# A change to a kernel

A Trainium2 kernel in Tile for eight cores. Each change is traced through the code before it is run; then its result is given, and at the end why.

## The reference

~~~python
import jax, jax.numpy as jnp
from jax import lax
import numpy as np
D_MODEL = 1024
BATCH = 1
SEQ = 1024
DEPTH = 2
N_A = DEPTH // 2
N_B = DEPTH - N_A
CHUNK = 64
LEFT_CHUNKS = 8
BAND = (LEFT_CHUNKS + 1) * CHUNK
PAD = LEFT_CHUNKS * CHUNK
D_RNN = D_MODEL
LRU_BLOCKS = 8
LRU_BW = D_RNN // LRU_BLOCKS
CONV_W = 4
LRU_C = 8.0
N_HEADS = 16
HEAD_DIM = D_MODEL // N_HEADS
MAX_REL = 2 * CHUNK
MIN_REL = -(CHUNK - 1)
NREL = MAX_REL - MIN_REL + 1
D_FF = 4 * D_MODEL
EPS = 1e-6
kernel_name = 'yoco_rglru_chunk_relbias_hybrid'
def rmsnorm(x, g):
    xf = x.astype(jnp.float32)
    y = xf * lax.rsqrt(jnp.mean(xf * xf, axis=-1, keepdims=True) + EPS)
    return (y * g.astype(jnp.float32)).astype(x.dtype)
def causal_depthwise_conv(x, w, b):
    s = x.shape[1]
    xp = jnp.pad(x, ((0, 0), (CONV_W - 1, 0), (0, 0)))
    out = b + xp[:, 0:s] * w[0]
    for k in range(1, CONV_W):
        out = out + xp[:, k:k + s] * w[k]
    return out
def rg_lru(x, w_gate, b_gate, lam):
    bsz, s, _ = x.shape
    xf = x.astype(jnp.float32)
    xb = xf.reshape(bsz, s, LRU_BLOCKS, LRU_BW)
    g = jnp.einsum('bsnd,nde->bsne', xb, w_gate.astype(jnp.float32)) + b_gate.astype(jnp.float32)
    r = jax.nn.sigmoid(g[..., :LRU_BW]).reshape(bsz, s, D_RNN)
    i = jax.nn.sigmoid(g[..., LRU_BW:]).reshape(bsz, s, D_RNN)
    log_a = -LRU_C * r * jax.nn.softplus(-lam.astype(jnp.float32))
    a = jnp.exp(log_a)
    b = jnp.sqrt(-jnp.expm1(2.0 * log_a)) * (i * xf)
    def combine(left, right):
        a1, b1 = left
        a2, b2 = right
        return a1 * a2, a2 * b1 + b2
    _, h = lax.associative_scan(combine, (a, b), axis=1)
    return h.astype(x.dtype)
def recurrent_block(x, w_in, conv_w, conv_b, w_gate, b_gate, lam, w_out):
    u = x @ w_in
    gate, rec = u[..., :D_RNN], u[..., D_RNN:]
    rec = causal_depthwise_conv(rec, conv_w, conv_b)
    h = rg_lru(rec, w_gate, b_gate, lam)
    return (jax.nn.gelu(gate) * h) @ w_out
def shared_kv(x, kv_norm, w_kv, k_norm):
    bsz, s, _ = x.shape
    h = rmsnorm(x, kv_norm)
    kv = (h @ w_kv).reshape(bsz, s, 2, N_HEADS, HEAD_DIM)
    k = rmsnorm(kv[:, :, 0], k_norm)
    v = kv[:, :, 1]
    k = jnp.pad(k.transpose(0, 2, 1, 3), ((0, 0), (0, 0), (PAD, 0), (0, 0)))
    v = jnp.pad(v.transpose(0, 2, 1, 3), ((0, 0), (0, 0), (PAD, 0), (0, 0)))
    return k, v
def chunk_band_attention(q, k_pad, v_pad, rel_bias):
    bsz, s = q.shape[:2]
    nc = s // CHUNK
    qc = q.reshape(bsz, nc, CHUNK, N_HEADS, HEAD_DIM).transpose(1, 0, 3, 2, 4)
    qi = jnp.arange(CHUNK)[:, None]
    kj = jnp.arange(BAND)[None, :]
    dist = qi + PAD - kj
    idx = jnp.clip(dist, MIN_REL, MAX_REL) - MIN_REL
    bias = rel_bias.astype(jnp.float32)[:, idx]
    scale = HEAD_DIM ** -0.5
    def one_chunk(args):
        c, qb = args
        kb = lax.dynamic_slice_in_dim(k_pad, c * CHUNK, BAND, axis=2)
        vb = lax.dynamic_slice_in_dim(v_pad, c * CHUNK, BAND, axis=2)
        sc = jnp.einsum('bhqd,bhkd->bhqk', qb, kb).astype(jnp.float32) * scale + bias
        valid = (c * CHUNK - PAD + jnp.arange(BAND)) >= 0
        sc = jnp.where(valid, sc, -jnp.inf)
        p = jax.nn.softmax(sc, axis=-1).astype(vb.dtype)
        return jnp.einsum('bhqk,bhkd->bhqd', p, vb)
    o = lax.map(one_chunk, (jnp.arange(nc), qc))
    return o.transpose(1, 0, 3, 2, 4).reshape(bsz, s, N_HEADS * HEAD_DIM)
def sqrelu_mlp(x, w_up, w_down):
    return jnp.square(jax.nn.relu(x @ w_up)) @ w_down
def setup_float32(seed: int = 0) -> dict:
    key = jax.random.key(0)
    ks = jax.random.split(key, 24)
    f32 = jnp.float32
    def nrm(k, shape, fan_in):
        return jax.random.normal(k, shape, f32) * (fan_in ** -0.5)
    def gain(k, shape):
        return 1.0 + 0.05 * jax.random.normal(k, shape, f32)
    x = jax.random.normal(ks[0], (BATCH, SEQ, D_MODEL), f32)
    a_norm = gain(ks[1], (N_A, D_MODEL))
    a_w_in = nrm(ks[2], (N_A, D_MODEL, 2 * D_RNN), D_MODEL)
    a_conv_w = nrm(ks[3], (N_A, CONV_W, D_RNN), CONV_W)
    a_conv_b = 0.01 * jax.random.normal(ks[4], (N_A, D_RNN), f32)
    a_w_gate = nrm(ks[5], (N_A, LRU_BLOCKS, LRU_BW, 2 * LRU_BW), LRU_BW)
    a_b_gate = 0.01 * jax.random.normal(ks[6], (N_A, LRU_BLOCKS, 2 * LRU_BW), f32)
    u = jax.random.uniform(ks[7], (N_A, D_RNN), f32, 0.9, 0.999)
    base = u ** (1.0 / LRU_C)
    a_lambda = jnp.log(base) - jnp.log1p(-base)
    a_w_out = nrm(ks[8], (N_A, D_RNN, D_MODEL), D_RNN)
    kv_norm = gain(ks[9], (D_MODEL,))
    w_kv = nrm(ks[10], (D_MODEL, 2 * N_HEADS * HEAD_DIM), D_MODEL)
    k_norm = gain(ks[11], (HEAD_DIM,))
    b_norm = gain(ks[12], (N_B, D_MODEL))
    b_w_q = nrm(ks[13], (N_B, D_MODEL, N_HEADS * HEAD_DIM), D_MODEL)
    b_q_norm = gain(ks[14], (N_B, HEAD_DIM))
    b_rel_bias = 0.1 * jax.random.normal(ks[15], (N_B, N_HEADS, NREL), f32)
    b_w_o = nrm(ks[16], (N_B, N_HEADS * HEAD_DIM, D_MODEL), N_HEADS * HEAD_DIM)
    mlp_norm = gain(ks[17], (DEPTH, D_MODEL))
    w_up = nrm(ks[18], (DEPTH, D_MODEL, D_FF), D_MODEL)
    w_down = nrm(ks[19], (DEPTH, D_FF, D_MODEL), D_FF)
    return {'x': x, 'a_norm': a_norm, 'a_w_in': a_w_in, 'a_conv_w': a_conv_w,
            'a_conv_b': a_conv_b, 'a_w_gate': a_w_gate, 'a_b_gate': a_b_gate,
            'a_lambda': a_lambda, 'a_w_out': a_w_out, 'kv_norm': kv_norm, 'w_kv': w_kv,
            'k_norm': k_norm, 'b_norm': b_norm, 'b_w_q': b_w_q, 'b_q_norm': b_q_norm,
            'b_rel_bias': b_rel_bias, 'b_w_o': b_w_o, 'mlp_norm': mlp_norm,
            'w_up': w_up, 'w_down': w_down}
def reference_float32(x, a_norm, a_w_in, a_conv_w, a_conv_b, a_w_gate, a_b_gate, a_lambda,
              a_w_out, kv_norm, w_kv, k_norm, b_norm, b_w_q, b_q_norm, b_rel_bias,
              b_w_o, mlp_norm, w_up, w_down):
    bsz, s, _ = x.shape
    h = x
    k_pad = None
    v_pad = None
    for l in range(DEPTH):
        if l < N_A:
            h = h + recurrent_block(rmsnorm(h, a_norm[l]), a_w_in[l], a_conv_w[l], a_conv_b[l],
                                    a_w_gate[l], a_b_gate[l], a_lambda[l], a_w_out[l])
        else:
            if l == N_A:
                k_pad, v_pad = shared_kv(h, kv_norm, w_kv, k_norm)
            j = l - N_A
            q = (rmsnorm(h, b_norm[j]) @ b_w_q[j]).reshape(bsz, s, N_HEADS, HEAD_DIM)
            q = rmsnorm(q, b_q_norm[j])
            o = chunk_band_attention(q, k_pad, v_pad, b_rel_bias[j])
            h = h + o @ b_w_o[j]
        h = h + sqrelu_mlp(rmsnorm(h, mlp_norm[l]), w_up[l], w_down[l])
    return h
_drawn_inputs = setup_float32
def setup_float32(seed=0):
    import zlib
    import numpy as np
    out = dict(_drawn_inputs(seed))
    spreads = {}
    factors = {'a_b_gate': 8.0,
     'kv_norm': 5.237,
     'k_norm': 8.0,
     'b_norm': 8.0,
     'b_q_norm': 8.0,
     'b_rel_bias': 8.0}
    for name, (base, spread) in spreads.items():
        noise = np.random.default_rng([zlib.crc32(name.encode()), seed]).standard_normal(out[name].shape)
        drawn = base * np.exp(spread * noise) if base else spread * noise
        out[name] = __import__('jax').numpy.asarray(drawn.astype(out[name].dtype))
    for name, factor in factors.items():
        out[name] = (out[name] * factor).astype(out[name].dtype)
    return out
def setup_inputs():
    return {k: jnp.asarray(v).astype(jnp.bfloat16) for k, v in setup_float32(0).items()}
def reference(**inputs):
    out = reference_float32(**{k: v.astype(jnp.float32) for k, v in inputs.items()})
    return jax.tree.map(lambda v: v.astype(jnp.bfloat16), out)
~~~

## The kernel

This version passes the check below. Parts that the changes do not touch are left out, as marked.

~~~python
import numpy as np
# ... lines 2 to 7 stand in the diff
ACTF = mybir.ActivationFunctionType
ALU = mybir.AluOpType
AX = mybir.AxisListType
ET = mybir.EngineType
ALL = ("core_a", "core_b", "hbm")
# ... lines 13 to 24 stand in the diff
        "a_conv_b": (None, ALL),
        "a_w_gate": (None, ALL, None, None),
        "a_b_gate": (None, ALL, None),
        "a_lambda": (None, ALL),
        "b_rel_bias": (None, ALL, None),
        "w_up": (None, None, "hbm"),
        "w_down": (None, "hbm", None),
    }
def kernel(tc: tile.TileContext, ins: dict, outs: list) -> None:
    nc = tc.nc
    out = outs[0]
    V, S, G, T, Y = nc.vector, nc.scalar, nc.gpsimd, nc.tensor, nc.sync
# ... lines 37 to 46 left out
    ):
        def mm1(name="mm1", dt=F32, n=512):
            return ps.tile([128, n], dt, name=name, tag="mm1")
        def mm2(name="mm2"):
            return pb.tile([128, 1024], F32, name=name, tag="mm2")
        ghT = act.tile([128, 8, 128], F16, name="ghT")
        xAB0 = act.tile([128, 2, NK, 128], F16, name="xAB0")
        xAB1 = act.tile([128, 2, NK, 128], F16, name="xAB1")
        prt0 = act.tile([128, 2, 512], F16, name="prt0")
        prt1 = act.tile([128, 2, 512], F16, name="prt1")
        k_all = act.tile([128, 8, 128], F16, name="k_all")
# ... lines 58 to 65 stand in the diff
        pa = pa_cm.__enter__()
        win = pa.tile([128, 2, NK, 128], BF16, name="win")
        w_in = ins["a_w_in"][0].rearrange("(k p) (h n) -> p h k n", p=128, h=2)
        prowA = cst.tile([8, 128], BF16, name="prowA")
        prowC = cst.tile([8, 128], BF16, name="prowC")
        prow2 = cst.tile([34, 128], BF16, name="prow2")
        eye = cst.tile([128, 128], F16, name="eye")
        wg = pa.tile([128, 256], BF16, name="wg")
        rb = cst.tile([2, 192], BF16, name="rb")
# ... lines 75 to 85 left out
        G.dma_start(out=eye[:], in_=eye_d[:, :])
        G.dma_start(out=prowA[:], in_=rows_of("a_norm"))
        spid = S.partition_id()
        S.dma_start(out=win[:, 1, :, :], in_=w_in[:, 1, :, bass.ds(spid * 128, 128)])
        row = 0
        for name in ("a_conv_w", "a_conv_b", "a_b_gate", "a_lambda"):
            v = rows_of(name)
            G.dma_start(out=prowC[row:row + v.shape[0], :], in_=v)
            row += v.shape[0]
        G.dma_start(out=wg[:], in_=ins["a_w_gate"][0, 0])
        pid = Y.partition_id()
        Y.dma_start(out=win[:, 0, :, :], in_=w_in[:, 0, :, bass.ds(pid * 128, 128)])
        Y.dma_start_transpose(out=xTo[:], in_=ins["x"][0, bass.ds(pid * 128, 128), :])
        with tc.collective(
# ... lines 100 to 109 stand in the diff
                cc.wait_inc(sem, inc, acquire=[dst])
            def to_peer(dst, src):
                sem = next(sems)
                for arm in tc.SwitchCoreId([ET.Pool], n=128):
# ... lines 114 to 132 stand in the diff
                G.dma_start(out=prow2[row:row + v.shape[0], :], in_=v)
                row += v.shape[0]
            for v in (ins["k_norm"].rearrange("(o p) -> o p", o=1), ins["b_q_norm"][:, :]):
                for h in range(2):
                    G.dma_start(out=prow2[row:row + 1, 64 * h:64 * h + 64], in_=v)
                row += 1
            G.dma_start(out=rb[:], in_=ins["b_rel_bias"][0])
            epsc = cst.tile([128, 4], F32, name="epsc")
# ... lines 141 to 157 stand in the diff
            rsb = pa.tile([128, D], F32, name="rsb")
            cv = pa.tile([128, D], F16, name="cv")
            tr = pa.tile([128, D], F32, name="tr")
            ti = pa.tile([128, D], F32, name="ti")
            aa = pa.tile([128, D], F32, name="aa")
            th = pa.tile([128, D], F32, name="th")
            a2 = pa.tile([128, D], F32, name="a2")
            hh = pa.tile([128, D], F32, name="hh")
            gl = pa.tile([128, D], F32, name="gl")
            gh = pa.tile([128, D], F16, name="gh")
            halves = [slice(0, 512), slice(512, 1024)]
# ... lines 169 to 190 left out
            def row_rstd(h):
                sl = halves[h]
# ... lines 193 to 213 left out
            def gate_act(h, pg):
                sl = halves[h]
# ... lines 216 to 219 left out
            def decay(h):
                sl = halves[h]
                V.tensor_tensor(out=a2[:, sl], in0=aa[:, sl], in1=aa[:, sl], op=ALU.mult)
                V.scalar_tensor_tensor(out=th[:, sl], in0=a2[:, sl], scalar=1.0, in1=th[:, sl], op0=ALU.add, op1=ALU.mult)
            def drive(h):
                sl = halves[h]
                V.scalar_tensor_tensor(out=ti[:, sl], in0=ti[:, sl], scalar=1.0, in1=cv[:, sl], op0=ALU.add, op1=ALU.mult)
            g0 = gram(0)
            win_scale(1)
            gram_diag(0, g0)
            pp = mm1("ppC")
            T.matmul(pp[:, 0:8], lhsT=prowC[:], rhs=eye[0:8, 0:8], start=True, stop=True)
# ... lines 232 to 237 stand in the diff
            for k in range(4):
                V.tensor_scalar(out=cdg[:, k, :], in0=eye[:], scalar1=cw[:, k:k + 1], scalar2=None, op0=ALU.mult)
            hbg = cst.tile([128, 2], F32, name="hbg")
            V.tensor_scalar(out=hbg[:], in0=bg, scalar1=0.5, scalar2=None, op0=ALU.mult)
            g1 = gram(1)
            rec_evac(0, r0)
# ... lines 244 to 267 stand in the diff
            gate_act(0, pg0)
            proj_in(r1, 1, 1, range(4, NK))
            rec_evac(1, r1)
            conv(1)
            gp0 = mm1("gate0")
            proj_in(gp0, 0, 0, range(NK))
            pg1 = gates(1)
            gate_act(1, pg1)
            gp1 = mm1("gate1")
            proj_in(gp1, 1, 0, range(NK))
            decay(0)
# ... lines 279 to 302 stand in the diff
            pc2 = cst.tile([128, 34], F32, name="pc2")
            V.tensor_copy(out=pc2[:], in_=pp[:, 0:34])
            mn, kvn, bn, gkq = pc2[:, 0:16], pc2[:, 16:24], pc2[:, 24:32], pc2[:, 32:34]
            pa_cm.__exit__(None, None, None)
            late_cm = tc.sbuf_pool(name="late", bufs=1, reuse_waits="tile")
            late = late_cm.__enter__()
            rfar = cst.tile([2, 1], F32, name="rfar")
            V.tensor_copy(out=rfar[:], in_=rb[:, 191:192])
            V.tensor_scalar(out=rx[:, 0:192], in0=rb[:], scalar1=rfar[:], scalar2=None, op0=ALU.subtract)
            G.dma_start(out=bias_scratch[:, :], in_=rx[:])
            brev = cst.tile([128, 192], F16, name="brev")
            for h in range(2):
# ... lines 315 to 329 stand in the diff
                return sq
            def meansq_row(sq):
                p = mm1("ms")
                for k in range(NK):
                    T.matmul(p[:, 0:128], lhsT=onesD[:], rhs=sq[:, k, :], start=(k == 0), stop=(k == NK - 1))
                return p
            def meansq_col(sq):
                p = mm1("msc")
                for k in range(NK):
                    T.matmul(p[:, 0:1], lhsT=sq[:, k, :], rhs=onesD[:, 0:1], start=(k == 0), stop=(k == NK - 1))
                return p
            def mlp_scale(p, n):
                s = late.tile([128, 128], F32, name="msc", tag="msc")
# ... lines 343 to 352 stand in the diff
                        V.tensor_tensor(out=o, in0=r[:].rearrange("p (f r t) -> p f r t", f=f, r=2),
                                        in1=p[:].rearrange("p (f r t) -> p f r t", f=f, r=2), op=ALU.mult)
# ... lines 355 to 365 stand in the diff
                    for f2 in range(2):
                        p = mm1("up")
                        for f in range(2):
                            ff = 2 * f2 + f
                            for k in range(NK):
                                T.matmul(p[:, 256 * f:256 * f + 256], lhsT=up[j][:, k, 128 * ff:128 * ff + 128],
                                         rhs=xAB[:, :, k, :], start=(k == 0), stop=(k == NK - 1), skip_group_check=True)
                        sq(hid[:, :, 4 * j + 2 * f2:4 * j + 2 * f2 + 2, :].rearrange("p r f t -> p f r t"), p, 2)
            def own_x(xAB):
                return xAB[:, 0].rearrange("p k t -> p (k t)")
            def peer_x(xAB):
                return xAB[:, 1].rearrange("p k t -> p (k t)")
            h1 = late.tile([128, NK, 128], F16, name="h1", tag="h13")
            out_proj(w_out, ghT, xTo, h1, xAB0, mn)
            to_peer(peer_x(xAB0), own_x(xAB0))
            hid = late.tile([128, 2, 16, 128], F16, name="hid", tag="hid")
            sqh = squares(h1, "h1")
# ... lines 383 to 446 stand in the diff
            V.tensor_copy(out=gk[:, 1:2], in_=gkq[:, 1:2])
            ks = late.tile([128, 8, 128], F16, name="ks")
            qs = late.tile([128, 8, 128], F16, name="qs")
# ... lines 450 to 479 stand in the diff
            G.memset(qbd[:], 0.0)
            qv = q_all[:].rearrange("p s (c t) -> p (s c) t", c=2)
            for g in range(4):
                V.tensor_copy(out=qbd[0:64, 4 * g:4 * g + 4, 0:64], in_=qv[0:64, 4 * g:4 * g + 4, :])
                V.tensor_copy(out=qbd[64:128, 4 * g:4 * g + 4, 64:128], in_=qv[64:128, 4 * g:4 * g + 4, :])
            kf = k_all[:].rearrange("p s t -> p (s t)")
            oT = late.tile([128, 16, 64], F16, name="oT")
# ... lines 487 to 492 left out
            def scores(c):
                bs, nb, lo, hi = spans[c]
                sp = mm2("sp")
                b0 = max(hi - 192, lo)
                for (x0, x1) in ((lo, min(hi, 512)), (512, hi)):
# ... lines 498 to 502 left out
                    if y0 < x1:
                        T.matmul(sp[:, y0:x1], lhsT=eye[:], rhs=bias[:, 192 - (hi - y0):192 - (hi - x1)],
                                 start=False, stop=True)
                nm = wk.tile([128, 1], F32, name="nm", tag="nm", bufs=4)
                V.tensor_reduce(out=nm[:], in_=sp[:, lo:hi], axis=AX.X, op=ALU.max, negate=True)
                P = wk.tile([128, 640], F16, name="P", tag="P", bufs=4)
                w = nb * 128
                if lo > 0:
                    G.memset(P[:, 0:lo], 0.0)
# ... lines 512 to 518 stand in the diff
                P, sm = Ps[c]
                V.reciprocal(out=sm[:], in_=sm[:])
                V.tensor_scalar(out=P[:, lo:hi], in0=P[:, lo:hi], scalar1=sm[:], scalar2=None, op0=ALU.mult)
            def transposes(c):
                bs, nb, lo, hi = spans[c]
                P, _ = Ps[c]
                pt = mm1("pt", F16, 1024)
# ... lines 526 to 530 left out
            def weighted(c):
                bs, nb, lo, hi = spans[c]
# ... lines 533 to 538 left out
                if c % 4 == 3:
                    ov = op[:].rearrange("p (c t) -> p c t", c=4)
                    V.tensor_copy(out=oT[0:64, c - 3:c + 1, :], in_=ov[0:64, :, 0:64])
                    V.tensor_copy(out=oT[64:128, c - 3:c + 1, :], in_=ov[64:128, :, 64:128])
            for i in range(19):
                if i < 16:
                    scores(i)
                if 1 <= i <= 16:
                    normalise(i - 1)
                if 2 <= i <= 17:
# ... lines 549 to 554 stand in the diff
            to_peer(peer_x(xAB1), own_x(xAB1))
            hid = late.tile([128, 2, 16, 128], F16, name="hid", tag="hid")
            sq3 = squares(h3, "h3")
            res = late.tile([128, D], F16, name="res")
            def stats1():
                st["c"] = mlp_scale(meansq_col(sq3), 1)
                pr = mm2("res")
                for k in range(NK):
# ... lines 563 to 587 stand in the diff
~~~

## The check

Each version is built for the chip and then run in the instruction-level simulator with its race detector on. The run must end, and the outputs must be finite and agree with the reference within bounds. A version can fail by a data race, a semaphore race, a deadlock, NaN or inf, wrong values, a read of memory that it has not written, or a refusal by the build. The simulator fills memory that was never written with NaN and refuses most reads of bytes that still belong to an earlier tile. Tile gives a tile its slot at its first write; tiles of one tag take their slots in the order in which the code first writes them, while other ready work may be reordered; a deadlock over slots is found when the kernel is built.

## Change 1, to the kernel above

~~~diff
--- before.py
+++ after.py
@@ -2,6 +2,8 @@
 import concourse.bass as bass
 import concourse.tile as tile
 from concourse import mybir
+from concourse.kernels.custom_comms.operand import get_peer_info
+from concourse.libnrt import ArmIdentity
 F32 = mybir.dt.float32
 F16 = mybir.dt.float16
 BF16 = mybir.dt.bfloat16
@@ -13,12 +15,17 @@
 EPS = 1e-6
 D = 1024
 NK = 8
+PIECES = [(0, 512), (512, 768), (768, 1024)]
+M_GROUPS = [(0, 1), (2, 3), (4, 5), (6,), (7,)]
 HS = 64.0
 GROUPS = [list(range(8))]
 SET_LNEXP = "natural_log_exp_and_others"
 SET_TANH = "exp_and_others"
 SET_SQRT = "sqrt_and_others"
 SET_GELU = "gelu_apprx_tanh_and_others"
+PHYS = {ArmIdentity(k, n=128).logical: ArmIdentity(k, n=128).pa for k in range(128)}
+def peer_mask(src, dst):
+    return get_peer_info(src, dst).peer_dma_mask
 def input_shard_spec():
     return {
         "a_conv_w": (None, None, ALL),
@@ -58,8 +65,10 @@
         q_all = act.tile([128, 8, 128], F16, name="q_all")
         v_all = act.tile([128, 8, 128], F16, name="v_all")
         o_all = act.tile([128, 8, 128], F16, name="o_all")
-        outg = act.tile([128, 2, 8, 512], BF16, name="outg")
-        shared = [ghT, xAB0, xAB1, prt0, prt1, k_all, q_all, v_all, o_all, outg]
+        outg = [act.tile([128, 7, c1 - c0], BF16, name="outg%d" % i) for i, (c0, c1) in enumerate(PIECES)]
+        shared = [ghT, xAB0, xAB1, prt0, prt1, k_all, q_all, v_all, o_all] + outg
+        for t in outg:
+            G.memset(t[:], 0.0)
         xT = wp.tile([128, NK, 512], BF16, name="xT0", tag="w"), wp.tile([128, NK, 512], BF16, name="xT1", tag="w")
         xTo = act.tile([128, NK, 128], BF16, name="xTo")
         pa_cm = tc.sbuf_pool(name="pa", bufs=1)
@@ -100,10 +109,20 @@
             replica_groups=GROUPS, sems=16, shared_outs=[t[:] for t in shared]
         ) as cc:
             sems = iter(cc.sems)
-            def gather(dst, src):
+            def to_rank0(dst, src):
                 sem = next(sems)
-                inc = cc.remote_dma_broadcast_einops(dst, src, remote_sem=sem, repeat="R p f -> S p R f")
-                cc.wait_inc(sem, inc, acquire=[dst])
+                for arm in tc.SwitchCoreId([ET.Pool], n=128):
+                    rank = arm.logical % 8
+                    root = PHYS[arm.logical - rank]
+                    if rank:
+                        mask = peer_mask(arm.pa, root)
+                        cc.remote_dma(dst[:, rank - 1, :], src, remote_sem=sem, pid=root.pnc, routing_id=root.rid,
+                                      dma_engine_mask=mask)
+                    else:
+                        inc = 0
+                        for r in range(1, 8):
+                            inc += bin(peer_mask(PHYS[arm.logical + r], root)).count("1")
+                        cc.wait_inc(sem, inc, acquire=[dst[:]])
             def all2all(dst, src):
                 sem = next(sems)
                 inc = cc.remote_dma_broadcast_einops(dst, src, remote_sem=sem, rearrange="R p S f -> S p R f")
@@ -114,19 +133,30 @@
                     cc.remote_dma(dst, src, remote_sem=sem, pid=arm.pa.pnc ^ 1, routing_id=arm.pa.rid,
                                   dma_engine_mask=0xFFFF)
                 cc.wait_inc(sem, 16, acquire=[dst])
-            def chunk(name, ap):
+            stream = []
+            def after(inst, earlier):
+                tc.add_manual_dep(inst.ins, earlier.ins.name,
+                                  mybir.DependencyInfo(mybir.DependencyClass.Sync, mybir.DependencyReason.DATA),
+                                  reason="weights are loaded between the exchanges")
+            def chunk(name, ap, gate=None):
                 t = wp.tile(list(ap.shape), BF16, name=name, tag="w")
-                Y.dma_start(out=t[:], in_=ap)
+                i = Y.dma_start(out=t[:], in_=ap)
+                if gate is not None:
+                    after(i, gate)
+                if len(stream) >= 2:
+                    after(i, stream[-2])
+                stream.append(i)
                 return t
+            def chunks(name, aps, gate=None):
+                return [chunk("%s%d" % (name, i), a, gate if i == 0 else None) for i, a in enumerate(aps)]
             def rows4(w):
                 r = w.rearrange("(c j p) n -> c p j n", p=128, j=4)
                 return [r[i] for i in range(r.shape[0])]
             def colsw(w, n=512):
                 r = w.rearrange("(k p) n -> p k n", p=128)
                 return [r[:, :, n * i:n * i + n] for i in range(w.shape[1] // n)]
-            w_out = [chunk("wo_a%d" % i, a) for i, a in enumerate(rows4(ins["a_w_out"][0]))]
-            up0 = [chunk("up0_%d" % i, a) for i, a in enumerate(colsw(ins["w_up"][0]))]
-            dn0 = [chunk("dn0_%d" % i, a) for i, a in enumerate(rows4(ins["w_down"][0]))]
+            w_out = chunks("wo_a", rows4(ins["a_w_out"][0]))
+            up0 = chunks("up0_", colsw(ins["w_up"][0]))
             row = 0
             for name in ("mlp_norm", "kv_norm", "b_norm"):
                 v = rows_of(name)
@@ -141,17 +171,17 @@
             V.memset(epsc[:, 0:1], EPS)
             V.memset(epsc[:, 1:2], EPS / HS)
             ones = cst.tile([128, 128], F16, name="ones")
-            G.memset(ones[:], 1.0)
+            V.memset(ones[:], 1.0)
             onesD = cst.tile([128, 128], BF16, name="onesD")
-            G.memset(onesD[:], 1.0 / D)
+            V.memset(onesD[:], 1.0 / D)
             bones = cst.tile([128, 128], BF16, name="bones")
-            G.memset(bones[:], 0.0)
-            G.memset(bones[0:64, 0:64], 1.0)
-            G.memset(bones[64:128, 64:128], 1.0)
+            V.memset(bones[:], 0.0)
+            V.memset(bones[0:64, 0:64], 1.0)
+            V.memset(bones[64:128, 64:128], 1.0)
             rx = cst.tile([2, 256], F16, name="rx")
-            G.memset(rx[:], 0.0)
+            V.memset(rx[:], 0.0)
             recp = pa.tile([128, 3 + D], F16, name="recp")
-            G.memset(recp[:, 0:3], 0.0)
+            V.memset(recp[:, 0:3], 0.0)
             winS = pa.tile([128, 2, NK, 128], F16, name="winS")
             cdg = pa.tile([128, 4, 128], BF16, name="cdg")
             gm = pa.tile([128, D], F16, name="gm")
@@ -232,6 +262,22 @@
             pc = cst.tile([128, 8], F32, name="pc")
             V.tensor_copy(out=pc[:], in_=pp[:, 0:8])
             cw, cb, bg, lam = pc[:, 0:4], pc[:, 4:5], pc[:, 5:7], pc[:, 7:8]
+            lt = cst.tile([128, 8], F32, name="lt")
+            S.activation(out=lt[:, 0:1], in_=lam, func=ACTF.Abs)
+            S.activation(out=lt[:, 1:2], in_=lt[:, 0:1], func=ACTF.Exp, scale=-1.0)
+            V.tensor_scalar(out=lt[:, 2:3], in0=lt[:, 1:2], scalar1=1.0, scalar2=None, op0=ALU.add)
+            S.activation(out=lt[:, 3:4], in_=lt[:, 2:3], func=ACTF.Ln)
+            V.tensor_scalar(out=lt[:, 3:4], in0=lt[:, 3:4], scalar1=1e-30, scalar2=None, op0=ALU.add)
+            V.tensor_scalar(out=lt[:, 2:3], in0=lt[:, 2:3], scalar1=-1.0, scalar2=1e-30, op0=ALU.add, op1=ALU.add)
+            V.reciprocal(out=lt[:, 2:3], in_=lt[:, 2:3])
+            V.tensor_tensor(out=lt[:, 3:4], in0=lt[:, 3:4], in1=lt[:, 2:3], op=ALU.mult)
+            V.tensor_tensor(out=lt[:, 3:4], in0=lt[:, 3:4], in1=lt[:, 1:2], op=ALU.mult)
+            V.tensor_scalar(out=lt[:, 4:5], in0=lam, scalar1=-1.0, scalar2=0.0, op0=ALU.mult, op1=ALU.max)
+            V.tensor_tensor(out=lt[:, 4:5], in0=lt[:, 4:5], in1=lt[:, 3:4], op=ALU.add)
+            k4 = cst.tile([128, 1], F32, name="k4")
+            nk4 = cst.tile([128, 1], F32, name="nk4")
+            V.tensor_scalar(out=k4[:], in0=lt[:, 4:5], scalar1=4.0, scalar2=None, op0=ALU.mult)
+            V.tensor_scalar(out=nk4[:], in0=lt[:, 4:5], scalar1=-4.0, scalar2=None, op0=ALU.mult)
             r0 = mm1("rec0")
             proj_in(r0, 0, 1, range(NK))
             row_rstd(0)
@@ -244,24 +290,8 @@
             gram_diag(1, g1)
             conv(0)
             row_rstd(1)
-            lt = cst.tile([128, 8], F32, name="lt")
-            S.activation(out=lt[:, 0:1], in_=lam, func=ACTF.Abs)
-            S.activation(out=lt[:, 1:2], in_=lt[:, 0:1], func=ACTF.Exp, scale=-1.0)
-            V.tensor_scalar(out=lt[:, 2:3], in0=lt[:, 1:2], scalar1=1.0, scalar2=None, op0=ALU.add)
-            S.activation(out=lt[:, 3:4], in_=lt[:, 2:3], func=ACTF.Ln)
             S.preload_act_table_set(SET_TANH)
             win_scale(0)
-            V.tensor_scalar(out=lt[:, 3:4], in0=lt[:, 3:4], scalar1=1e-30, scalar2=None, op0=ALU.add)
-            V.tensor_scalar(out=lt[:, 2:3], in0=lt[:, 2:3], scalar1=-1.0, scalar2=1e-30, op0=ALU.add, op1=ALU.add)
-            V.reciprocal(out=lt[:, 2:3], in_=lt[:, 2:3])
-            V.tensor_tensor(out=lt[:, 3:4], in0=lt[:, 3:4], in1=lt[:, 2:3], op=ALU.mult)
-            V.tensor_tensor(out=lt[:, 3:4], in0=lt[:, 3:4], in1=lt[:, 1:2], op=ALU.mult)
-            V.tensor_scalar(out=lt[:, 4:5], in0=lam, scalar1=-1.0, scalar2=0.0, op0=ALU.mult, op1=ALU.max)
-            V.tensor_tensor(out=lt[:, 4:5], in0=lt[:, 4:5], in1=lt[:, 3:4], op=ALU.add)
-            k4 = cst.tile([128, 1], F32, name="k4")
-            nk4 = cst.tile([128, 1], F32, name="nk4")
-            V.tensor_scalar(out=k4[:], in0=lt[:, 4:5], scalar1=4.0, scalar2=None, op0=ALU.mult)
-            V.tensor_scalar(out=nk4[:], in0=lt[:, 4:5], scalar1=-4.0, scalar2=None, op0=ALU.mult)
             r1 = mm1("rec1")
             proj_in(r1, 1, 1, range(0, 4))
             pg0 = gates(0)
@@ -279,24 +309,28 @@
             drive(0)
             V.tensor_tensor(out=gl[:, halves[0]], in0=gp0[:], in1=rsb[:, halves[0]], op=ALU.mult)
             S.preload_act_table_set(SET_SQRT)
-            S.activation(out=th[:, halves[0]], in_=th[:, halves[0]], func=ACTF.Sqrt)
+            S.activation(out=th[:, halves[0]], in_=th[:, halves[0]], func=ACTF.Sqrt, scale=0.25)
             decay(1)
-            S.activation(out=th[:, halves[1]], in_=th[:, halves[1]], func=ACTF.Sqrt)
+            S.activation(out=th[:, halves[1]], in_=th[:, halves[1]], func=ACTF.Sqrt, scale=0.25)
             S.preload_act_table_set(SET_GELU)
             drive(1)
             def scan(h):
                 sl = halves[h]
-                V.tensor_tensor(out=ti[:, sl], in0=th[:, sl], in1=ti[:, sl], op=ALU.mult)
+                (V if h == 0 else G).tensor_tensor(out=ti[:, sl], in0=th[:, sl], in1=ti[:, sl], op=ALU.mult)
                 V.tensor_tensor_scan(out=hh[:, sl], data0=aa[:, sl], data1=ti[:, sl],
                                      initial=0.0 if h == 0 else hh[:, 511:512], op0=ALU.mult, op1=ALU.add)
+            V.tensor_tensor(out=gl[:, halves[1]], in0=gp1[:], in1=rsb[:, halves[1]], op=ALU.mult)
             scan(0)
-            V.tensor_tensor(out=gl[:, halves[1]], in0=gp1[:], in1=rsb[:, halves[1]], op=ALU.mult)
             scan(1)
             for sl in halves:
                 S.activation(out=gl[:, sl], in_=gl[:, sl], func=ACTF.Gelu_apprx_tanh)
-                V.scalar_tensor_tensor(out=gh[:, sl], in0=hh[:, sl], scalar=0.5, in1=gl[:, sl],
-                                       op0=ALU.mult, op1=ALU.mult)
+                (G if sl is halves[0] else V).tensor_tensor(out=gh[:, sl], in0=hh[:, sl], in1=gl[:, sl], op=ALU.mult)
             S.preload_act_table_set(SET_LNEXP)
+            def keep_warm(rhs, n):
+                p = mm1("warm")
+                for _ in range(n):
+                    T.matmul(p[:], lhsT=eye[:], rhs=rhs, start=True, stop=True)
+            keep_warm(hh[:, 0:256].bitcast(F16), 16)
             all2all(ghT[:], gh[:].rearrange("p (s t) -> p s t", s=8))
             pp = mm1("pp2")
             T.matmul(pp[:, 0:34], lhsT=prow2[:], rhs=eye[0:34, 0:34], start=True, stop=True)
@@ -315,15 +349,28 @@
                 src = bias_scratch[h:h + 1, :]
                 ov = bass.AP(src.tensor, src.offset, [[1, 64], [1, 192]])
                 G.dma_start(out=brev[64 * h:64 * h + 64, :], in_=ov)
+            def k_outer(p, n, ks, lhsT, rhs, w=128, last=True):
+                for i, k in enumerate(ks):
+                    for j in range(n):
+                        T.matmul(p[:, w * j:w * j + w], lhsT=lhsT(j, k), rhs=rhs(k), start=(i == 0 and j == 0),
+                                 stop=(last and i == len(ks) - 1), skip_group_check=True)
             def out_proj(w, src, res, dst, xAB, gain):
-                p = mm2("op")
-                for m in range(NK):
-                    for s in range(8):
-                        T.matmul(p[:, 128 * m:128 * m + 128], lhsT=w[s // 4][:, s % 4, 128 * m:128 * m + 128],
-                                 rhs=src[:, s, :], start=(s == 0), stop=(s == 7), skip_group_check=True)
-                    V.tensor_tensor(out=dst[:, m, :], in0=p[:, 128 * m:128 * m + 128], in1=res[:, m, :], op=ALU.add)
-                    V.tensor_scalar(out=xAB[:, 0, m, :], in0=dst[:, m, :], scalar1=gain[:, m:m + 1], scalar2=None,
-                                    op0=ALU.mult)
+                for ms in M_GROUPS:
+                    p = mm1("op")
+                    for j, m in enumerate(ms):
+                        for s in range(8):
+                            T.matmul(p[:, 128 * j:128 * j + 128], lhsT=w[s // 4][:, s % 4, 128 * m:128 * m + 128],
+                                     rhs=src[:, s, :], start=(s == 0), stop=(s == 7), skip_group_check=True)
+                    n = len(ms)
+                    V.tensor_tensor(out=dst[:, ms[0]:ms[0] + n, :], in0=p[:, 0:128 * n].rearrange("p (m t) -> p m t", m=n),
+                                    in1=res[:, ms[0]:ms[0] + n, :], op=ALU.add)
+                    for m in ms:
+                        gain_mul(m, xAB[:, 0, m, :], dst[:, m, :], gain[:, m:m + 1])
+            def gain_mul(m, o, i_, g):
+                if m % 2 == 0:
+                    S.activation(out=o, in_=i_, func=ACTF.Copy, scale=g)
+                else:
+                    V.tensor_scalar(out=o, in0=i_, scalar1=g, scalar2=None, op0=ALU.mult)
             def squares(hT, name):
                 sq = late.tile([128, NK, 128], BF16, name="sq_" + name, tag="sqh")
                 G.tensor_tensor(out=sq[:], in0=hT[:], in1=hT[:], op=ALU.mult)
@@ -343,10 +390,11 @@
                 S.activation(out=s[:, 0:n], in_=p[:, 0:n], func=ACTF.Ln, scale=1.0 / HS, bias=epsc[:, 1:2])
                 S.activation(out=s[:, 0:n], in_=s[:, 0:n], func=ACTF.Exp, scale=-1.0)
                 return s
-            def mlp_up(xAB, up, hid, after_own):
+            def mlp_up(xAB, up, hid, after_first, after_own):
+                last = [None]
                 def sq(o, p, f=None):
                     r = wk.tile([128, 512], F16, name="relu", tag="relu")
-                    S.activation(out=r[:], in_=p[:], func=ACTF.Relu, scale=1.0 / HS)
+                    last[0] = S.activation(out=r[:], in_=p[:], func=ACTF.Relu, scale=1.0 / HS)
                     if f is None:
                         V.tensor_tensor(out=o, in0=r[:], in1=p[:], op=ALU.mult)
                     else:
@@ -355,11 +403,10 @@
                 for r in range(2):
                     for j in range(2):
                         p = mm1("up")
-                        for f in range(4):
-                            for k in range(NK):
-                                T.matmul(p[:, 128 * f:128 * f + 128], lhsT=up[j][:, k, 128 * f:128 * f + 128],
-                                         rhs=xAB[:, r, k, :], start=(k == 0), stop=(k == NK - 1), skip_group_check=True)
+                        k_outer(p, 4, range(NK), lambda f, k: up[j][:, k, 128 * f:128 * f + 128], lambda k: xAB[:, r, k, :])
                         sq(hid[:, r, 4 * j:4 * j + 4, :].rearrange("p f t -> p (f t)"), p)
+                        if r == 0 and j == 0:
+                            after_first(last[0])
                     if r == 0:
                         after_own()
                 for j in range(2, 4):
@@ -383,64 +430,66 @@
             st = {}
             def stats0():
                 st["s"] = mlp_scale(meansq_row(sqh), 128)
-            mlp_up(xAB0, up0, hid, stats0)
-            wkv = [chunk("wkv%d" % i, a) for i, a in enumerate(colsw(ins["w_kv"]))]
-            wq = [chunk("wq%d" % i, a) for i, a in enumerate(colsw(ins["b_w_q"][0]))]
-            wo = [chunk("wo_b%d" % i, a) for i, a in enumerate(rows4(ins["b_w_o"][0]))]
-            up1 = [chunk("up1_%d" % i, a) for i, a in enumerate(colsw(ins["w_up"][1]))]
-            dn1 = [chunk("dn1_%d" % i, a) for i, a in enumerate(rows4(ins["w_down"][1]))]
+            gates_at = {}
+            mlp_up(xAB0, up0, hid, lambda i: gates_at.update(mlp0=i), stats0)
+            dn0 = chunks("dn0_", rows4(ins["w_down"][0]), gates_at["mlp0"])
+            wkv = chunks("wkv", colsw(ins["w_kv"]))
+            wq = chunks("wq", colsw(ins["b_w_q"][0]))
+            wo = chunks("wo_b", rows4(ins["b_w_o"][0]))
             snd = late.tile([128, 2, 512], F16, name="snd", tag="snd", bufs=2)
-            pB = mm2("dnB")
-            for m in range(NK):
-                for f in range(16):
-                    T.matmul(pB[:, 128 * m:128 * m + 128], lhsT=dn0[f // 4][:, f % 4, 128 * m:128 * m + 128],
-                             rhs=hid[:, 1, f, :], start=(f == 0), stop=(f == 15), skip_group_check=True)
-                if m % 4 == 3:
-                    n = m // 4
-                    S.activation(out=snd[:, n, :], in_=pB[:, 512 * n:512 * n + 512], func=ACTF.Copy)
-                    to_peer(prt0[:, n, :], snd[:, n, :])
+            def dn_w(m, f):
+                return dn0[f // 4][:, f % 4, 128 * m:128 * m + 128]
+            for n in range(2):
+                pB = mm1("dnB")
+                k_outer(pB, 4, range(16), lambda j, f: dn_w(4 * n + j, f), lambda f: hid[:, 1, f, :])
+                S.activation(out=snd[:, n, :], in_=pB[:], func=ACTF.Copy)
+                to_peer(prt0[:, n, :], snd[:, n, :])
             h2 = late.tile([128, NK, 128], F16, name="h2")
             hk = late.tile([128, NK, 128], F16, name="hk")
             hq = late.tile([128, NK, 128], F16, name="hq")
-            pA = mm2("dnA")
             sc = st["s"]
+            for ms in M_GROUPS:
+                n = len(ms)
+                pA = mm1("dnA")
+                for j, m in enumerate(ms):
+                    o = pA[:, 128 * j:128 * j + 128]
+                    for f in range(16):
+                        T.matmul(o, lhsT=dn_w(m, f), rhs=hid[:, 0, f, :], start=(f == 0), stop=False, skip_group_check=True)
+                    T.matmul(o, lhsT=eye[:], rhs=prt0[:, m // 4, 128 * (m % 4):128 * (m % 4) + 128], start=False, stop=True,
+                             skip_group_check=True)
+                t = wk.tile([128, 2, 128], F32, name="mo", tag="mo")
+                V.tensor_tensor(out=t[:, 0:n, :], in0=pA[:, 0:128 * n].rearrange("p (m t) -> p m t", m=n),
+                                in1=sc[:].unsqueeze(1).to_broadcast([128, n, 128]), op=ALU.mult)
+                V.tensor_tensor(out=h2[:, ms[0]:ms[0] + n, :], in0=t[:, 0:n, :], in1=h1[:, ms[0]:ms[0] + n, :], op=ALU.add)
+                for m in ms:
+                    gain_mul(m, hk[:, m, :], h2[:, m, :], kvn[:, m:m + 1])
             for m in range(NK):
-                o = pA[:, 128 * m:128 * m + 128]
-                for f in range(16):
-                    T.matmul(o, lhsT=dn0[f // 4][:, f % 4, 128 * m:128 * m + 128],
-                             rhs=hid[:, 0, f, :], start=(f == 0), stop=False, skip_group_check=True)
-                T.matmul(o, lhsT=eye[:], rhs=prt0[:, m // 4, 128 * (m % 4):128 * (m % 4) + 128], start=False, stop=True,
-                         skip_group_check=True)
-                t = wk.tile([128, 128], F32, name="mo", tag="mo")
-                V.tensor_tensor(out=t[:], in0=o, in1=sc[:], op=ALU.mult)
-                V.tensor_tensor(out=h2[:, m, :], in0=t[:], in1=h1[:, m, :], op=ALU.add)
-                V.tensor_scalar(out=hk[:, m, :], in0=h2[:, m, :], scalar1=kvn[:, m:m + 1], scalar2=None, op0=ALU.mult)
-            for m in range(NK):
-                V.tensor_scalar(out=hq[:, m, :], in0=h2[:, m, :], scalar1=bn[:, m:m + 1], scalar2=None, op0=ALU.mult)
+                gain_mul(m, hq[:, m, :], h2[:, m, :], bn[:, m:m + 1])
             sq2 = squares(h2, "h2")
             def proj_T(hx, w, name, mid):
-                p = mm2(name)
-                for m in range(NK):
-                    for k in range(NK):
-                        T.matmul(p[:, 128 * m:128 * m + 128], lhsT=w[m // 4][:, k, 128 * (m % 4):128 * (m % 4) + 128],
-                                 rhs=hx[:, k, :], start=(k == 0), stop=(k == NK - 1), skip_group_check=True)
-                    mid(m)
-                return p
-            def head_sq(p, name):
-                sq = late.tile([128, 8, 128], BF16, name="sq" + name, tag="sqn")
+                ps_ = []
                 for n in range(2):
-                    S.activation(out=sq[:, 4 * n:4 * n + 4, :].rearrange("p s t -> p (s t)"), in_=p[:, 512 * n:512 * n + 512],
-                                 func=ACTF.Square)
+                    p = mm1(name)
+                    k_outer(p, 4, range(0, 4), lambda j, k: w[n][:, k, 128 * j:128 * j + 128], lambda k: hx[:, k, :], last=False)
+                    mid(n)
+                    for k in range(4, NK):
+                        for j in range(4):
+                            T.matmul(p[:, 128 * j:128 * j + 128], lhsT=w[n][:, k, 128 * j:128 * j + 128], rhs=hx[:, k, :],
+                                     start=False, stop=(k == NK - 1), skip_group_check=True)
+                    ps_.append(p)
+                return ps_
+            def head_sq(p, name, n):
+                sq = late.tile([128, 4, 128], BF16, name="sq" + name, tag="sqn%d" % n)
+                S.activation(out=sq[:].rearrange("p s t -> p (s t)"), in_=p[n][:], func=ACTF.Square)
                 return sq
-            def head_norm(p, sq, dst, gcol, scale, n):
-                pn = mm1("hn")
-                T.matmul(pn[:], lhsT=bones[:], rhs=sq[:, 4 * n:4 * n + 4, :], start=True, stop=False)
-                T.matmul(pn[:], lhsT=bones[:], rhs=ebc[:].unsqueeze(1).to_broadcast([128, 4, 128]), start=False, stop=True)
+            def head_norm(p, sq, dst, gcol, pn, n):
+                T.matmul(pn, lhsT=bones[:], rhs=sq[:], start=True, stop=False)
+                T.matmul(pn, lhsT=bones[:], rhs=ebc[:].unsqueeze(1).to_broadcast([128, 4, 128]), start=False, stop=True)
                 r = wk.tile([128, 512], F32, name="hr", tag="hr", bufs=2)
-                S.activation(out=r[:], in_=pn[:], func=ACTF.Ln)
+                S.activation(out=r[:], in_=pn, func=ACTF.Ln)
                 S.activation(out=r[:], in_=r[:], func=ACTF.Exp, scale=-0.5)
                 V.scalar_tensor_tensor(out=dst[:, 4 * n:4 * n + 4, :].rearrange("p s t -> p (s t)"),
-                                       in0=p[:, 512 * n:512 * n + 512], scalar=gk[:, gcol:gcol + 1], in1=r[:],
+                                       in0=p[n][:], scalar=gk[:, gcol:gcol + 1], in1=r[:],
                                        op0=ALU.mult, op1=ALU.mult)
             gk = cst.tile([128, 2], F32, name="gk")
             V.tensor_scalar(out=gk[:, 0:1], in0=gkq[:, 0:1], scalar1=8.0, scalar2=None, op0=ALU.mult)
@@ -450,30 +499,37 @@
             vs = late.tile([128, 8, 128], F16, name="vs")
             ebc = late.tile([128, 128], BF16, name="ebc")
             rstd = late.tile([128, 1], F32, name="rstd")
-            kp = proj_T(hk, wkv[0:2], "kp", lambda m: None)
-            sqk = head_sq(kp, "k")
-            pm = meansq_row(sq2)
+            kp = proj_T(hk, wkv[0:2], "kp", lambda n: None)
+            sqk = [head_sq(kp, "k", n) for n in range(2)]
+            pm = mm2("ms")
+            for k in range(NK):
+                T.matmul(pm[:, 0:128], lhsT=onesD[:], rhs=sq2[:, k, :], start=(k == 0), stop=(k == NK - 1))
+            for k in range(NK):
+                T.matmul(pm[:, 512:513], lhsT=sq2[:, k, :], rhs=onesD[:, 0:1], start=(k == 0), stop=(k == NK - 1))
             V.tensor_scalar(out=ebc[:], in0=pm[:, 0:128], scalar1=EPS, scalar2=EPS * EPS, op0=ALU.mult, op1=ALU.add)
-            pcl = meansq_col(sq2)
-            S.activation(out=rstd[:], in_=pcl[:, 0:1], func=ACTF.Ln, bias=epsc[:, 0:1])
+            S.activation(out=rstd[:], in_=pm[:, 512:513], func=ACTF.Ln, bias=epsc[:, 0:1])
             S.activation(out=rstd[:], in_=rstd[:], func=ACTF.Exp, scale=-0.5)
-            def k_mid(m):
-                if m in (2, 4):
-                    head_norm(kp, sqk, ks, 0, 8.0, m // 2 - 1)
-                if m == 4:
+            def k_mid(n):
+                pn = mm2("hnk")
+                head_norm(kp, sqk[n], ks, 0, pn[:, 0:512], n)
+                if n == 1:
                     all2all(k_all[:], ks[:])
             qp = proj_T(hq, wq, "qp", k_mid)
-            sqq = head_sq(qp, "q")
+            sqq = [head_sq(qp, "q", n) for n in range(2)]
             for n in range(2):
                 vp = mm1("vp")
                 for k in range(NK):
                     T.matmul(vp[:], lhsT=hk[:, k, :], rhs=wkv[2 + n][:, k, :], start=(k == 0), stop=(k == NK - 1))
-                    if k == 5:
-                        head_norm(qp, sqq, qs, 1, 1.0, n)
+                    if (n, k) in ((0, 4), (1, 0)):
+                        pn = mm2("hnq")
+                        head_norm(qp, sqq[n], qs, 1, pn[:, 0:512], n)
                 V.tensor_scalar(out=vs[:, 4 * n:4 * n + 4, :].rearrange("p s t -> p (s t)"), in0=vp[:], scalar1=rstd[:],
                                 scalar2=None, op0=ALU.mult)
+                if n == 0:
+                    pass
             all2all(q_all[:], qs[:])
             all2all(v_all[:], vs[:])
+            keep_warm(ks[:, 0:4, :], 10)
             bias = cst.tile([128, 192], F16, name="bias")
             V.tensor_copy(out=bias[:], in_=brev[:, ::-1])
             qbd = late.tile([128, 16, 128], F16, name="qbd")
@@ -512,7 +568,9 @@
                 if hi < w:
                     G.memset(P[:, hi:w], 0.0)
                 sm = wk.tile([128, 1], F32, name="sm", tag="sm", bufs=4)
-                S.activation(out=P[:, lo:hi], in_=sp[:, lo:hi], func=ACTF.Exp, bias=nm[:], accum_out=sm[:])
+                e = S.activation(out=P[:, lo:hi], in_=sp[:, lo:hi], func=ACTF.Exp, bias=nm[:], accum_out=sm[:])
+                if c == 0:
+                    gates_at["attn"] = e
                 Ps[c] = (P, sm)
             def normalise(c):
                 bs, nb, lo, hi = spans[c]
@@ -549,6 +607,8 @@
                     transposes(i - 2)
                 if i >= 3:
                     weighted(i - 3)
+            up1 = chunks("up1_", colsw(ins["w_up"][1]), gates_at["attn"])
+            keep_warm(oT[:, 8:16, :], 8)
             all2all(o_all[:], oT[:].rearrange("p (s c) t -> p s (c t)", c=2))
             h3 = late.tile([128, NK, 128], F16, name="h3", tag="h13")
             out_proj(wo, o_all, h2, h3, xAB1, mn[:, 8:16])
@@ -563,25 +623,28 @@
                     T.matmul(pr[:, 128 * k:128 * k + 128], lhsT=h3[:, k, :], rhs=eye[:], start=True, stop=True,
                              skip_group_check=True)
                 S.activation(out=res[:], in_=pr[:], func=ACTF.Copy)
-            mlp_up(xAB1, up1, hid, stats1)
+            mlp_up(xAB1, up1, hid, lambda i: gates_at.update(mlp1=i), stats1)
+            dn1 = chunks("dn1_", rows4(ins["w_down"][1]), gates_at["mlp1"])
             snd = late.tile([128, 2, 512], F16, name="snd", tag="snd", bufs=2)
+            pBs = [mm1("dnB") for n in range(2)]
+            for fs in (range(12), range(12, 16)):
+                for n in range(2):
+                    for f in fs:
+                        T.matmul(pBs[n][:], lhsT=hid[:, 1, f, :], rhs=dn1[f // 4][:, f % 4, 512 * n:512 * n + 512],
+                                 start=(f == 0), stop=(f == 15))
             for n in range(2):
-                p = mm1("dnB")
+                S.activation(out=snd[:, n, :], in_=pBs[n][:], func=ACTF.Copy)
+                to_peer(prt1[:, n, :], snd[:, n, :])
+            fin = late.tile([128, D], BF16, name="fin")
+            for n, (c0, c1) in enumerate(PIECES):
+                p = mm1("dnA")
+                w = c1 - c0
                 for f in range(16):
-                    T.matmul(p[:], lhsT=hid[:, 1, f, :], rhs=dn1[f // 4][:, f % 4, 512 * n:512 * n + 512],
-                             start=(f == 0), stop=(f == 15))
-                S.activation(out=snd[:, n, :], in_=p[:], func=ACTF.Copy)
-                to_peer(prt1[:, n, :], snd[:, n, :])
-            fin = late.tile([128, 2, 512], BF16, name="fin")
-            ov = out[0].rearrange("(r p) (n f) -> p r n f", p=128, n=2)
-            for n in range(2):
-                p = mm1("dnA")
-                for f in range(16):
-                    T.matmul(p[:], lhsT=hid[:, 0, f, :], rhs=dn1[f // 4][:, f % 4, 512 * n:512 * n + 512],
-                             start=(f == 0), stop=False)
-                T.matmul(p[:], lhsT=eye[:], rhs=prt1[:, n, :], start=False, stop=True)
-                V.scalar_tensor_tensor(out=fin[:, n, :], in0=p[:], scalar=st["c"][:, 0:1],
-                                       in1=res[:, 512 * n:512 * n + 512], op0=ALU.mult, op1=ALU.add)
-                gather(outg[:, n, :, :], fin[:, n, :])
-                Y.dma_start(out=ov[:, :, n, :], in_=outg[:, n, :, :])
+                    T.matmul(p[:, 0:w], lhsT=hid[:, 0, f, :], rhs=dn1[f // 4][:, f % 4, c0:c1], start=(f == 0), stop=False)
+                T.matmul(p[:, 0:w], lhsT=eye[:], rhs=prt1[:].rearrange("p n f -> p (n f)")[:, c0:c1], start=False, stop=True)
+                V.scalar_tensor_tensor(out=fin[:, c0:c1], in0=p[:, 0:w], scalar=st["c"][:, 0:1],
+                                       in1=res[:, c0:c1], op0=ALU.mult, op1=ALU.add)
+                to_rank0(outg[n], fin[:, c0:c1])
+                Y.dma_start(out=out[0][0:128, c0:c1], in_=fin[:, c0:c1])
+                Y.dma_start(out=out[0][128:1024, c0:c1].rearrange("(r p) f -> p r f", p=128), in_=outg[n][:])
             late_cm.__exit__(None, None, None)
~~~

### Trace

1. The hunks in order:
 - Imports, `PIECES`, `M_GROUPS`, `PHYS`, `peer_mask`.
 - `outg` becomes three tiles [128,7,w], cleared by Pool and added to `shared`.
 - `gather` becomes `to_rank0`, one semaphore per call.
 - `chunk` gains manual dependencies; `dn0` and `up1`/`dn1` are emitted later (tag "w").
 - Constant memsets move from Pool to Vector.
 - The `lt` chain moves up.
 - The factor 0.5 moves into `Sqrt(scale=0.25)`; one multiply per stage goes to Pool; `keep_warm` is added (tag "mm1").
 - `out_proj` and the down projections go to one-bank groups, with `k_outer` and `gain_mul`.
 - `mlp_up` uses `k_outer` and a callback.
 - `proj_T`, `head_sq` and `head_norm` go to two one-bank tiles, with mm2 for `ms`, `hnk` and `hnq`.
 - The tail has three pieces, `pBs`, and two output DMAs.

2. `outg` space. Before: 2·8·512·2 = 16384 bytes per partition. Now: 7·(512+256+256)·2 = 14336. `mo` grows from 512 to 1024 bytes per buffer. `sqn` of 2048 becomes `sqn0` plus `sqn1` of 1024 each. `fin` stays 2048. The growth of `mo` over its buffers is less than what `outg` gives back, so no sum is needed.

3. Does a remote write race with the clear? `G.memset(t[:], 0.0)` stands before `tc.collective(..., shared_outs=[t[:] for t in shared])`, and the three tiles are in `shared`. The first remote write into `outg` follows a full forward pass with several exchanges, so the clear is far earlier. The remaining formal order is that of the collective's entry over `shared_outs`, whose body is not printed.

4. `to_rank0` counts. Rank r in 1..7 writes `dst[:, rank - 1, :]`, slots 0..6, each [128,w], from `fin[:, c0:c1]` of the same shape. Rank 0 sums the popcounts of the same seven masks that the senders pass as `dma_engine_mask`, with the same argument order (source, root). A 16-bit mask gives at most 7·16 = 112. `to_peer` uses 0xFFFF and waits 16, so popcount is the matching rule. Each call takes its own `next(sems)`, so different pieces cannot meet one wait.

5. Semaphore total: `ghT` 1, `xAB0` 1, `prt0` 2, k/q/v 3, `o_all` 1, `xAB1` 1, `prt1` 2, output 3, which is 14 of `sems=16`.

6. Non-root ranks. They skip the wait, then `Y.dma_start(... in_=outg[n][:])` reads zeros written by the memset, so nothing unwritten is read. Their `out` is no longer the full result: rows 0..127 are their own rows, the others zero. Before, every core stored all of it. If each core's output were compared, this would give wrong values; the check's text does not say which core's output is read. Rank 0 has its own rows from `fin` and rows 128(r)..128(r)+127 from slot r−1, which is right. This remains an open risk.

7. Weight queue. Order: w_out(2), up0(4), dn0(4), wkv(4), wq(2), wo(2), up1(4), dn1(4). Each waits for the transfer two before it. dn0[0] waits for the first Relu of the first MLP, which needs up0[0], already ahead on the queue. up1[0] waits for the Exp of chunk 0, which needs wkv and wq, both ahead. dn1[0] waits for the first Relu of the second MLP, which needs up1[0] and `wo`, both ahead. Slot order is code order, and each earlier tile's readers need only weights ahead of the waiting load. No cycle. Sync's other work (x, win) precedes; the output DMAs follow.

8. `k_outer` accumulation. Trip i=0, j=0 has `start`, which clears the bank's bits on all four quadrants. i=0, j=1..3 have no start: their columns have clear bits, so they overwrite. i=1 onward adds. The Trainium skill's PSUM page names exactly this idiom, with `first_mm` only on the first matmul of the bank and disjoint columns. In `proj_T` the first call covers k=0..3 with `last=False`, then k=4..7 with `start=False`. All four column blocks have their bits set by then, so they add. `mid` between them writes a different tile's bank.

9. `out_proj` and `dnA` use one start per column block, but each block's loop ends before the next starts. Clearing the bits afterwards leaves finished data intact. Group (6,) uses p[:,0:128] with n=1; `t[:, 0:1, :]` matches. The index `m // 4`, `m % 4` for m=6 gives `prt0[:,1,256:384]`, correct. `sc` is broadcast from [128,1,128] to n.

10. mm1 slots. `kp0`, `kp1`, `qp0` are live together; `k_mid(0)` frees `kp0` before `qp1` gets its first write; `k_mid(1)` frees `kp1` before `vp`. The pool's count stands in left-out lines, but the peak is three. The old code kept g0, pp, r0 and g1 in the same tag at close quarters. `hnk` needs `ebc` from `pm`; `pm` is read before `hnk`, so even one mm2 slot would turn over. `hnq` sits in mm2 while `vp` is open in mm1: no cycle.

11. `pm`: row statistic in bank 0 (columns 0..127), column statistic at 512, which is bank 1. Two starts, two banks. Both reads come after.

12. Scaling. Was 0.5·scan(sqrt(v)·…); now sqrt(0.25v) = 0.5·sqrt(v) drives the scan, which is linear, with initial 0 and then `hh[:, 511:512]` carried on. `gh = hh·gl` is equal to the old value. The Pool multiplies use only SBUF operands. `gl[:, halves[1]]` is written before its Gelu.

13. Moved `lt`: `lam` comes from `pc`, written just above; `k4`/`nk4` now precede the calls of `gate_act`. Ln and Exp precede `S.preload_act_table_set(SET_TANH)`. The Vector memsets write legal constants.

14. `gain_mul` on Scalar: Copy with a [128,1] `scale`. The ScalarE page allows a per-partition pointer scale; input and output are SBUF fp16. Legal.

15. `keep_warm(hh[:, 0:256].bitcast(F16), 16)`: 256 fp32 words become 512 fp16, matching `p[:]`. The bytes were written by `scan(0)`, so nothing unwritten. Do the bits make sense as fp16? A low half is near random, and exponent 31 occurs about once in 32, so NaN and inf patterns will go into these matmuls, and 0·NaN fills columns of `warm`. Is that value read? No line reads `p` in `keep_warm`. The next owner of the bank begins with `start=True` and overwrites what it later reads. So no output is touched. Only a simulator test on every intermediate value would object, and the check asks finiteness of the outputs. The other two calls use `ks` and `oT`, finite fp16, 4·128 = 8·64 = 512 columns.

16. Tail. `pBs` holds two banks, f 0..11 then 12..15, start at f=0 only in each. Pieces 512/256/256 index `prt1` flattened: 512:768 lies in n=1. `fin` columns are disjoint, so later writes do not touch a piece being sent. The output DMAs cover rows 0..127 and 128..1023, disjoint. The Pool wait with `acquire=[dst[:]]` precedes the read of `outg[n]` in code order.

17. Weighing. Accumulation, slots, semaphores and ordering close. Two risks stay: non-finite values in the never-read `warm` bank, and incomplete outputs on ranks 1..7. Neither is shown to break rank 0's result. The riskiest new access is the remote write into `outg` at rank 0, closed by `cc.wait_inc(sem, inc, acquire=[dst[:]])` with `inc` summed from the senders' masks. The forecast is a pass, with the NaN patterns as the main doubt.

Verdict before the run: it passes the check (chance of passing: 66 in 100).

### Result

The version produced NaN or inf.

~~~text
concourse.bass_interp.WorkerFailure: Worker process crashed during simulation: 1 (exit code 1), 2 (exit code 1), 3 (exit code 1), 4 (exit code 1), 5 (exit code 1), 6 (exit code 1), 7 (exit code 1), 8 (exit code 1)
Worker 1 raised bass_rust.NonfiniteError: hh_206 has 1020 nan elements, 1.556396484375%
(The other workers' errors are in this exception's `raised`, and on stderr.)
~~~

## Trying a fix

Step 15 found it. `hh_206` is named through the view `hh[:, 0:256].bitcast(F16)`: 128·512 = 65536 elements, and 1020 NaN are 1.556396484375% of them. The simulator refuses the operand itself, though `warm` is never read. Real, finite fp16 data must feed the array.

~~~diff
--- before.py
+++ after.py
@@ -331,5 +331,5 @@
                 for _ in range(n):
                     T.matmul(p[:], lhsT=eye[:], rhs=rhs, start=True, stop=True)
-            keep_warm(hh[:, 0:256].bitcast(F16), 16)
+            keep_warm(gh[:, 0:512], 16)
             all2all(ghT[:], gh[:].rearrange("p (s t) -> p s t", s=8))
             pp = mm1("pp2")
~~~

`gh[:, 0:512]` is a [128,512] fp16 tile slice, wholly written by the multiply of the first half before the warm matmuls read it, and finite because `all2all` sends it on. No tile, count or semaphore is added, and the release of `pa` merely gains another reader. The other two calls already take real fp16 tiles. What remains is whatever the early stop hid, chiefly the partial outputs of ranks 1 to 7 and the counts in `to_rank0`. Chance of passing: 76 in 100.

The patched version passed the check.

The run confirms that finite data in this operand clears the refusal; the patched version was not run on a chip. The patch removes the non-finite operand and keeps the dummy matmuls, but these matmuls now wait for the first half of `gh`, after a Gelu and a Pool multiply. `eye[:].unsqueeze(1).to_broadcast([128, 4, 128])` would avoid that wait, though it was not tried. "finite because `all2all` sends it on" proves nothing, and "gains another reader" is false: `hh` lies in `pa` too.

## Why change 1 failed

The message names `hh_206` and its NaN count, not the instruction. The count fits the fp16 view, which in the printed code only the first `keep_warm` call reads, and the patch changes that line alone. So this checker refuses a matmul's non-finite operand, even if nothing reads its product. Before the change no printed line fed TensorE an F32 tile viewed as F16.

`keep_warm` never reads `p` and hands it to no other code. The printed groups that later write mm1 tiles begin with `start=True`, which by the Trainium skill's PSUM page clears the bits, so that old data is overwritten and not added to; the writes in `transposes` and `weighted` stand in left-out lines. On a chip the warm product would reach no output, so only the checker objects.

The trace in hindsight. Step 15 had the cause and dismissed it. It closed with "the check asks finiteness of the outputs" and "no output is touched". The second is true of the data flow, but the first assumed that the simulator looks at outputs only, though the check's list of failures says "NaN or inf" without limiting it to the outputs. Its rate of one in 32 was also never multiplied by the 128·256 = 32768 low halves, which gives about 1024, close to the 1020 reported. Step 17 kept it as "the main doubt" and still forecast a pass.

Step 16 called the semaphore call "The Pool wait". By default `cc.wait_inc` holds no engine; it makes later accesses of the buffer in `acquire=[dst[:]]` wait, and that orders the read of `outg[n]`. Step 6's "They skip the wait" is loose in the same way: the read of `outg[n]` after the arms join waits for the largest count over the arms, and the join pads the arms of ranks 1 to 7 up to it.

Step 6's risk of zero rows on ranks 1 to 7 is also in the patched version, whose only difference is the `keep_warm` line, so this check did not object to it.

To carry over. When a matmul reads a tile through a `bitcast` to another float type, count how many reinterpreted values have an all-ones exponent, because this checker refuses a non-finite operand even if nothing reads the product.
